# A change to a kernel

A Trainium2 kernel in raw Bass. Each change is traced through the code before it is run; then its result is given, and at the end why.

## The inputs

From the reference program:

~~~python
D_MODEL = 1024
BATCH = 1
SEQ = 2048
DEPTH = 1
CHUNK = 64
HEAD_DIM = 64
FOX_HEADS = 8
SWA_HEADS = 8
SWA_KV_HEADS = 2
WINDOW = 128
WINDOW_CHUNKS = WINDOW // CHUNK
Q_BLOCK = 128
FOX_WIDTH = FOX_HEADS * HEAD_DIM
SWA_WIDTH = SWA_HEADS * HEAD_DIM
SWA_KV_WIDTH = SWA_KV_HEADS * HEAD_DIM
SPLIT_SIZES = (FOX_WIDTH, FOX_WIDTH, FOX_WIDTH, FOX_HEADS, FOX_WIDTH,
               SWA_WIDTH, SWA_KV_WIDTH, SWA_KV_WIDTH, SWA_WIDTH,
               D_MODEL, D_MODEL)
D_IN = sum(SPLIT_SIZES)
EPS = 1e-6
NEG_INF = -1e30
kernel_name = "hybrid_fox_swa_gated_block"
_drawn_inputs = setup_inputs
def setup_inputs(seed: int = 0) -> dict:
    key = jax.random.key(seed)
    ks = jax.random.split(key, 16)
    f32 = jnp.float32
    nrm = lambda k, shape, s: jax.random.normal(k, shape, f32) * s
    return {
        "x": nrm(ks[0], (BATCH, SEQ, D_MODEL), 1.0),
        "c": nrm(ks[1], (BATCH, D_MODEL), 1.0),
        "w_ada": nrm(ks[2], (DEPTH, D_MODEL, 3 * D_MODEL), 0.5 * D_MODEL ** -0.5),
        "b_ada": nrm(ks[3], (DEPTH, 3 * D_MODEL), 0.01),
        "norm_g": 1.0 + nrm(ks[4], (DEPTH, D_MODEL), 0.02),
        "w_in": nrm(ks[5], (DEPTH, D_MODEL, D_IN), D_MODEL ** -0.5),
        "b_forget": jax.random.uniform(ks[6], (DEPTH, FOX_HEADS), f32, 1.0, 4.0),
        "fox_q_g": 1.0 + nrm(ks[7], (DEPTH, HEAD_DIM), 0.02),
        "fox_k_g": 1.0 + nrm(ks[8], (DEPTH, HEAD_DIM), 0.02),
        "w_o_fox": nrm(ks[9], (DEPTH, FOX_WIDTH, D_MODEL), FOX_WIDTH ** -0.5),
        "swa_q_g": 1.0 + nrm(ks[10], (DEPTH, HEAD_DIM), 0.02),
        "swa_k_g": 1.0 + nrm(ks[11], (DEPTH, HEAD_DIM), 0.02),
        "swa_sinks": nrm(ks[12], (DEPTH, SWA_HEADS), 0.5),
        "w_o_swa": nrm(ks[13], (DEPTH, SWA_WIDTH, D_MODEL), SWA_WIDTH ** -0.5),
        "w_out": nrm(ks[14], (DEPTH, D_MODEL, D_MODEL), D_MODEL ** -0.5),
    }
def setup_inputs(seed=0):
    import zlib
    import numpy as np
    out = dict(_drawn_inputs(seed))
    spreads = {}
    factors = {'b_ada': 8.0,
     'norm_g': 8.0,
     'fox_q_g': 8.0,
     'fox_k_g': 8.0,
     'swa_q_g': 8.0,
     'swa_k_g': 8.0,
     'swa_sinks': 8.0}
    for name, (base, spread) in spreads.items():
        noise = np.random.default_rng([zlib.crc32(name.encode()), seed]).standard_normal(out[name].shape)
        drawn = base * np.exp(spread * noise) if base else spread * noise
        out[name] = __import__('jax').numpy.asarray(drawn.astype(out[name].dtype))
    for name, factor in factors.items():
        out[name] = (out[name] * factor).astype(out[name].dtype)
    return out
~~~

## The kernel

This version passes the check below. Parts that the changes do not touch are left out, as marked.

~~~python
from contextlib import ExitStack
import math
import numpy as np
import concourse.bass as bass
from concourse import mybir
from concourse.alu_op_type import AluOpType as ALU
F32 = mybir.dt.float32
F32R = mybir.dt.float32r
BF16 = mybir.dt.bfloat16
ACT = mybir.ActivationFunctionType
AX = mybir.AxisListType
P = 128
D = 1024
S = 2048
KT = D // P
TT = S // P
HD = 64
FOX_H, SWA_H, KV_H = 8, 8, 2
FW, SW, KW = FOX_H * HD, SWA_H * HD, KV_H * HD
CHUNK = 64
COLS = 512
# ... lines 22 to 33 left out
R_Q, R_K, R_QB, R_KB = 0, FW, 2 * FW, 2 * FW + SW
class Steps:
    def __init__(self, eng, sem):
        self.eng, self.sem, self.n, self.local = eng, sem, 0, 0
# ... lines 38 to 42 left out
    def settle(self, ins):
        self.did(ins)
        self.eng.wait_ge(self.sem, self.n)
# ... lines 46 to 58 left out
    sb = lambda name, shape, dt=F32: ctx.enter_context(nc.sbuf_tensor(name, shape, dt))
    sem = lambda name: ctx.enter_context(nc.semaphore(name))
# ... lines 61 to 77 left out
        row = wada[0][0:1, :]
# ... lines 79 to 85 left out
        lo_dve, dve_steps = sem("p_lod"), sem("p_dve")
# ... lines 87 to 236 left out
def project(nc, io, keep, dram):
    ctx = ExitStack()
    sb = lambda name, shape, dt=F32: ctx.enter_context(nc.sbuf_tensor(name, shape, dt))
    sem = lambda name: ctx.enter_context(nc.semaphore(name))
    hTh, hTl = keep["hTh"], keep["hTl"]
    BANKS, ST, WG = 4, 4, 2
    NT = S // COLS
    N_NORM, N_Z, N_G = 3, 2, 2 * D // COLS
# ... lines 245 to 251 left out
    with ctx:
        wraw = keep["wraw"]
        Wh, Wl = sb("Wh", [P, KT, COLS], F32R), sb("Wl", [P, KT, COLS], F32R)
        st = [sb(f"st{k}", [P, COLS]) for k in range(ST)]
        qn = [sb(f"qn{k}", [P, COLS]) for k in range(2)]
        qThl = sb("qThl", [P, 4, COLS], F32R)
        qTh, qTl = [qThl[:, k, :] for k in range(2)], [qThl[:, 2 + k, :] for k in range(2)]
        sq = sb("sq", [P, COLS])
        var, sd, rs = sb("var", [P, 2, FOX_H]), sb("nsd", [P, 2, FOX_H]), sb("nrs", [P, 2, FOX_H])
# ... lines 261 to 272 left out
        bank = [ctx.enter_context(nc.psum_tensor(f"pj{k}", [P, COLS], F32)) for k in range(BANKS)]
# ... lines 274 to 281 left out
        qT_stored = [sem(f"j_qs{k}") for k in range(2)]
        st_dve, st_act = sem("j_std"), sem("j_sta")
        stored = [sem(f"j_st{k}") for k in range(ST)]
        vl_stored = [sem(f"j_vl{k}") for k in range(2)]
# ... lines 286 to 290 left out
        act_steps, dve_steps = sem("j_act"), sem("j_dve")
# ... lines 292 to 311 left out
        def _(sp):
            for n, name in enumerate(("fox_q_g", "fox_k_g", "swa_q_g", "swa_k_g")):
                sp.dma_start(gains[:, n, :], io[name].to_broadcast([P, HD])).then_inc(small_in, 16)
# ... lines 315 to 327 stand in the diff
                    if k >= WG:
# ... lines 329 to 349 stand in the diff
                    sp.wait_ge(st_dve, i * TT + (2 * TT + t + 1))
                    m, b = t // NT, t % NT
                    sp.dma_start(dram["z"][bass.ds(i * COLS + m * P, P), b * COLS:(b + 1) * COLS], st[t % ST][:]).then_inc(stored[t % ST], 16)
# ... lines 353 to 532 left out
        def _(dve):
# ... lines 534 to 536 left out
            steps = Steps(dve, dve_steps)
# ... lines 538 to 542 left out
            def split_low(g):
                for k in range(KT):
                    n = g * KT + k
                    dve.wait_ge(w_hi, n + 1)
# ... lines 547 to 555 stand in the diff
                by_head = lambda ap: ap[:, 0:w].rearrange("p (h d) -> p h d", d=HD)
                dve.wait_ge(sq_done, n + 1)
                steps.settle(nc.vector.tensor_reduce(var[:, u, 0:heads], by_head(sq), AX.X, ALU.add))
# ... lines 559 to 643 left out
def attend(nc, io, keep, dram):
    ctx = ExitStack()
    sb = lambda name, shape, dt=F32: ctx.enter_context(nc.sbuf_tensor(name, shape, dt))
    sem = lambda name: ctx.enter_context(nc.semaphore(name))
    yT, ident = keep["yT"], keep["ident"]
    JB = 4
    QW = S // JB
    GH = SWA_H // KV_H
# ... lines 652 to 654 left out
    steps = []
    first, last = {}, {}
# ... lines 657 to 663 left out
    NS = len(steps)
    blocks = sorted(last, key=lambda b: last[b])
    NBLK = len(blocks)
    number = {b: e for e, b in enumerate(blocks)}
    ends = {last[b]: e for e, b in enumerate(blocks)}
    def shape_of(n):
        kind, i, x = steps[n]
        if kind == "f":
# ... lines 672 to 678 stand in the diff
    for kind, starts in (("f", [(i, first["f", i]) for i in range(NB)]), ("s", [(t, first["s", 2 * t]) for t in range(TT)])):
        due = NS
        for i, start in reversed(starts):
            row = min(start - ROW_LEAD, due)
# ... lines 683 to 693 left out
    START = at[0]
    at_step = {n: [u for u, d in enumerate(at) if d == n] for n in range(START, NS)}
# ... lines 696 to 698 left out
    def when(due):
        table = {}
        for i, n in due:
            table.setdefault(max(n, START), []).append(i)
        return lambda n: table.get(n, ())
    row_step = lambda kind, i: at[row_item(kind, i)]
    k_due = when((h, START if h < 2 else last["f", (h - 2) * JB + 3] + 1) for h in range(FOX_H))
    q_due = when((i, START if i < NQ else last["f", i - NQ] + 1) for i in range(NB))
    v_due = when(((h, c), START if not h else last["f", h * JB - 1] - 15 + 4 * c + 4) for h in range(FOX_H) for c in range(JB))
    s_due = when((t, START if t < 2 else last["s", 2 * t - 3] + 1) for t in range(TT))
# ... lines 709 to 746 stand in the diff
        mask0 = PT[2][:, 2 * CHUNK:2 * CHUNK + P]
        dist = [(PT[0][:, 0:WIN], PT[0][:, WIN:2 * WIN]), (PT[1][:, 0:P], PT[1][:, P:2 * P]),
# ... lines 749 to 775 stand in the diff
            def load_q(i):
                h, j, u = i // JB, i % JB, i % NQ
# ... lines 778 to 807 stand in the diff
                    sp.wait_ge(y_done, e - NZ + 1)
                if kind == "f":
                    source = dram["z"][i // JB * HD:(i // JB + 1) * HD, i % JB * QW:(i % JB + 1) * QW]
                    tile = Z[e % NZ][0:HD, :]
                else:
                    t, g = i // 2, i % 2
                    source = dram["z"][FW + g * GH * HD:FW + (g + 1) * GH * HD, t * P:(t + 1) * P].rearrange("(h d) n -> d h n", d=HD)
                    tile = Z[e % NZ][0:HD, :].rearrange("d (h n) -> d h n", n=P)
                sp.dma_start(tile, source).then_inc(z_in[e % NZ], 16)
# ... lines 817 to 838 stand in the diff
                    load_k(h)
# ... lines 840 to 845 left out
                for e in z_due(n):
# ... lines 847 to 868 stand in the diff
            pool.memset(mask0, 0.0).then_inc(init, 1)
            pool.wait_ge(init, 1)
            pool.affine_select(out=mask0, in_=mask0, compare_op=ALU.is_ge, fill=NEG, base=0,
                               pattern=[[-1, P]], channel_multiplier=1).then_inc(init, 1)
# ... lines 873 to 886 stand in the diff
                                   ALU.subtract).then_inc(low_done, 1)
        @block.tensor
        def _(pe):
            def row_max(u):
# ... lines 891 to 894 left out
                if a is None and kind == "f":
                    pe.wait_ge(nmax_done, i + 1)
                    nc.tensor.transpose(bank[0:JB, 0:P], nmax[:, i % 2, :], ident[:]).then_inc(mx_done, 1)
                elif a is None:
                    pe.wait_ge(sink_exp, i + 1)
                    nc.tensor.transpose(bank[0:2 * SWA_H, 0:P], shift[:, i % 2].rearrange("p a h -> p (a h)"), ident[:]).then_inc(mx_done, 1)
# ... lines 901 to 909 stand in the diff
                    nc.tensor.matmul(bank[:, 0:w], Qa[i % NQ][0:HD + 2, a * P:(a + 1) * P], Ka[h % 2][0:HD + 2, c * QW:c * QW + w],
                                     start=True, stop=True).then_inc(mx_done, 1)
                else:
# ... lines 913 to 916 left out
                    off, h0 = s_off(i), a * GH + 2 * c
# ... lines 918 to 922 left out
            def score(n):
                kind, i, x = steps[n]
                if n >= NSC:
                    pe.wait_ge(exp_done, n - NSC + 1)
                bank = bank_s[n % NSC]
                if n == 0:
                    pe.wait_ge(bias_ready, 3 * SWA_H + 2)
# ... lines 930 to 936 stand in the diff
                    mm = nc.tensor.matmul(bank[:, 0:w], Kb[h % 2][:, keys], Qb[u][:, q], start=False, stop=not diagonal)
                    if diagonal:
                        mm = nc.tensor.matmul(bank[:, 0:P], maskr[:], identr[:], start=False, stop=True)
                else:
# ... lines 941 to 943 left out
                    heads = slice(g * GH, (g + 1) * GH)
                    rows, width, keys = (P, P, slice(CHUNK, WIN)) if x == "A" else (HD, CHUNK, slice(0, CHUNK))
# ... lines 946 to 948 left out
                    mm = nc.tensor.matmul(out, identr[0:rows, 0:rows], (biasA if x == "A" else biasB)[:, heads, :], start=False, stop=True)
                mm.then_inc(scored, 1)
            def gather(n):
                kind, i, x = steps[n]
                e = number[kind, i]
                out = bank_o[e % 2]
# ... lines 955 to 982 stand in the diff
                if 0 <= n + AHEAD < NS:
# ... lines 984 to 987 left out
        def _(act):
# ... lines 989 to 995 left out
            def exp(n):
                rows, w = shape_of(n)
# ... lines 998 to 1000 left out
                if n >= NP:
                    act.wait_ge(low_done, n - NP + 1)
                nc.scalar.activation(PT[n % NP][0:rows, 0:w], bank_s[n % NSC][0:rows, 0:w], ACT.Exp).then_inc(exp_done, 1)
            def cast(n):
                rows, w = shape_of(n)
# ... lines 1006 to 1021 stand in the diff
                    elif kind == "s" and (a, c) == (KV_H - 1, 1):
                        act.wait_ge(sink_added, i + 1)
                        nc.scalar.activation(shift[:, i % 2, 1], shift[:, i % 2, 1], ACT.Exp).then_inc(sink_exp, 1)
# ... lines 1025 to 1030 stand in the diff
            for k in range(2):
                nc.vector.memset(Ka[k][HD:HD + 4, :].bitcast(F32), 1.0).then_inc(cleared, 1)
            for k in range(2):
# ... lines 1034 to 1041 stand in the diff
            st.settle(nc.vector.memset(part_max[:], NEG))
            lo, hi = slice(0, HD), slice(HD, P)
# ... lines 1044 to 1054 left out
            def take(u):
# ... lines 1056 to 1058 left out
                    dve.wait_ge(bias_ready, 2)
                bank = bank_m[u % NMX]
# ... lines 1061 to 1071 stand in the diff
                    full = w if c < j else w - P
                    if full:
# ... lines 1074 to 1084 left out
                else:
                    off, h0 = s_off(i), a * GH + 2 * c
                    nc.vector.tensor_reduce(top[:, i % 2, h0:h0 + 2], bank[:, 0:2 * WIN].rearrange("p (h n) -> p h n", n=WIN)[:, :, off:],
                                            AX.X, ALU.max).then_inc(mx_read, 1)
                    if (a, c) == (KV_H - 1, 1):
                        dve.wait_ge(mx_read, u + 1)
                        if i >= 2:
# ... lines 1092 to 1130 stand in the diff
    w_in = [*early, *(ctx.enter_context(nc.semaphore(f"{tag}_win{k}")) for k in range(EARLY, RING))]
    w_hi, w_split = (ctx.enter_context(nc.semaphore(f"{tag}_{n}")) for n in ("whi", "wsplit"))
# ... lines 1133 to 1139 left out
    def high(act, k):
        act.wait_ge(w_in[k % RING], 16 * (k // RING + 1))
        nc.scalar.activation(Wh[:, k, :], ring[k % RING], ACT.Copy).then_inc(w_hi, 1)
    def low(dve, k):
# ... lines 1144 to 1146 left out
def merge(nc, io, keep, dram):
    ctx = ExitStack()
    sb = lambda name, shape, dt=F32: ctx.enter_context(nc.sbuf_tensor(name, shape, dt))
    sem = lambda name: ctx.enter_context(nc.semaphore(name))
    yT = keep["yT"]
# ... lines 1152 to 1164 left out
        load, high, low, w_split = split_rows(nc, ctx, "m", sources, ring, Wh, Wl)
# ... lines 1166 to 1253 left out
def output(nc, io, keep, dram, out):
    ctx = ExitStack()
    sb = lambda name, shape, dt=F32: ctx.enter_context(nc.sbuf_tensor(name, shape, dt))
    sem = lambda name: ctx.enter_context(nc.semaphore(name))
    yT = keep["yT"]
    N = 512
    with ctx:
# ... lines 1261 to 1267 left out
        load, high, low, w_split = split_rows(nc, ctx, "o", [io["w_out"][0, k * P:(k + 1) * P, :] for k in range(KT)], ring, Wh, Wl,
                                              keep["w_out_in"])
        gate_in, x_sem = sem("o_gate"), [sem(f"o_x{k}") for k in range(3)]
        m_hi, m_split, mm_done, scaled, added = sem("o_mhi"), sem("o_msplit"), sem("o_mm"), sem("o_scaled"), sem("o_added")
        stored = [sem(f"o_st{k}") for k in range(2)]
# ... lines 1273 to 1326 left out
        def _(dve):
# ... lines 1328 to 1335 left out
            for t in range(TT):
# ... lines 1337 to 1342 left out
                dve.wait_ge(scaled, t + 1)
                dve.wait_ge(x_sem[t % 3], 16 * (t // 3 + 1))
                nc.vector.tensor_tensor(o[t % 2][:], o[t % 2][:], x_in[t % 3][:], ALU.add).then_inc(added, 1)
# ... lines 1346 to 1359 stand in the diff
    }
    with ExitStack() as ctx:
        keep = {"ident": ctx.enter_context(nc.sbuf_tensor("ident", [P, P], F32)),
                "siluc": ctx.enter_context(nc.sbuf_tensor("siluc", [P, KT], F32))}
        with ExitStack() as early:
            keep["hTh"] = early.enter_context(nc.sbuf_tensor("hTh", [P, KT, S], F32R))
            keep["hTl"] = early.enter_context(nc.sbuf_tensor("hTl", [P, KT, S], F32R))
            keep["wraw"] = [early.enter_context(nc.sbuf_tensor(f"wraw{k}", [P, COLS], F32)) for k in range(RAW)]
            keep["w_in"] = [ctx.enter_context(nc.semaphore(f"w_in{k}")) for k in range(RAW)]
            condition_and_norm(nc, io, keep)
            project(nc, io, keep, dram)
        keep["yT"] = ctx.enter_context(nc.sbuf_tensor("yT", [P, KT, S], F32))
        attend(nc, io, keep, dram)
        keep["w_raw"] = [ctx.enter_context(nc.sbuf_tensor(f"w_raw{k}", [P, D], F32)) for k in range(2)]
# ... lines 1374 to 1392 left out
~~~

## The check

Each version is built for the chip and then run in the instruction-level simulator with its race detector on. The run must end, and the outputs must be finite and agree with the reference within bounds. A version can fail by a data race, a semaphore race, a deadlock, NaN or inf, wrong values, a read of memory that it has not written, or a refusal by the build. The simulator fills memory that was never written with NaN and refuses most reads of bytes that still belong to an earlier tile.

## Change 1, to the kernel above

~~~diff
--- before.py
+++ after.py
@@ -315,13 +315,12 @@
             with nc.allow_non_contiguous_dma(reason="columns of small vectors"):
                 sp.dma_start(bf[:], io["b_forget"].rearrange("a h -> h a")).then_inc(small_in, 16)
                 sp.dma_start(wf[:], io["w_in"][0, :, C_F:C_F + FOX_H].rearrange("(k p) n -> p k n", p=P)).then_inc(small_in, 16)
-            def store_norm(g, row0, heads):
+            def store_norm(g, row0, width, swapped):
                 for t in range(TT):
                     sp.wait_ge(qT_done, g * TT + t + 2 + 1)
-                    for side, tile in (("qkh", qTh[t % 2].bitcast(F32)), ("qkl", qTl[t % 2].bitcast(F32))):
-                        sp.dma_start(dram[side][bass.ds(row0, heads * HD), t * P:(t + 1) * P]
-                                     .rearrange("(b p) n -> p b n", p=P),
-                                     tile[:, 0:heads * HD].rearrange("p (b n) -> p b n", n=P)
+                    for side, tile in enumerate((qTl, qTh) if swapped else (qTh, qTl)):
+                        sp.dma_start(dram["qk"][row0:row0 + width, side, t * P:(t + 1) * P].rearrange("(b p) n -> p b n", p=P),
+                                     tile[t % 2][:, 0:width].bitcast(F32).rearrange("p (b n) -> p b n", n=P)
                                      ).then_inc(qT_stored[t % 2], 16)
             def load_gate(k0):
                 for k in (k0, k0 + 1):
@@ -329,21 +328,24 @@
                         sp.wait_ge(g_mm, k - WG + 1)
                     sp.dma_start(wg[k % WG][:], io["w_ada"][0, k * P:(k + 1) * P, 2 * D:3 * D]).then_inc(wg_in[k % WG], 16)
             load_gate(0)
-            with sp.Fori(0, N_NORM) as i:
-                store_norm(i, i * COLS + R_Q, FOX_H)
+            for g, row0 in enumerate((R_Q, R_K, R_QB)):
+                store_norm(g, row0, FW, row0 == R_K)
             load_gate(2)
             for t in range(TT):
                 sp.wait_ge(qT_done, N_NORM * TT + t + 2 + 1)
-                for side, tile in (("qkh", qTh[t % 2].bitcast(F32)), ("qkl", qTl[t % 2].bitcast(F32))):
-                    sp.dma_start(dram[side][R_KB:R_KB + KW, t * P:(t + 1) * P], tile[:, 0:P]).then_inc(qT_stored[t % 2], 16)
+                for side, tile in enumerate((qTl, qTh)):
+                    sp.dma_start(dram["qk"][R_KB:R_KB + KW, side, t * P:(t + 1) * P], tile[t % 2][:, 0:P].bitcast(F32)
+                                 ).then_inc(qT_stored[t % 2], 16)
                 sp.wait_ge(st_dve, t + 1)
-                sp.dma_start(dram["v"][t * P:(t + 1) * P, :, FW:FW + KW], st[t % ST][:, 0:2 * KW].rearrange("p (s n) -> p s n", n=KW)
+                sp.dma_start(dram["v"][t * P:(t + 1) * P, FOX_H:, :], st[t % ST][:, 0:2 * KW].rearrange("p (g n) -> p g n", n=2 * HD)
                              ).then_inc(stored[t % ST], 16)
             load_gate(4)
             for t in range(TT):
                 sp.wait_ge(st_dve, TT + t + 1)
-                sp.dma_start(dram["v"][t * P:(t + 1) * P, 0, 0:FW], st[t % ST][:]).then_inc(stored[t % ST], 16)
-                sp.dma_start(dram["v"][t * P:(t + 1) * P, 1, 0:FW], qn[t % 2][:]).then_inc(vl_stored[t % 2], 16)
+                low, high = (dram["v"][t * P:(t + 1) * P, 0:FOX_H, half * HD:(half + 1) * HD] for half in range(2))
+                by_head = lambda tile: tile[:].rearrange("p (h d) -> p h d", d=HD)
+                sp.dma_start(high, by_head(st[t % ST])).then_inc(stored[t % ST], 16)
+                sp.dma_start(low, by_head(qn[t % 2])).then_inc(vl_stored[t % 2], 16)
             load_gate(6)
             with sp.Fori(0, N_Z) as i:
                 for t in range(TT):
@@ -547,9 +549,10 @@
                     nc.vector.tensor_tensor(Wl[:, k, :], wraw[k % RAW][:], Wh[:, k, :].bitcast(F32),
                                             ALU.subtract).then_inc(w_split, 1)
             def values(t):
-                low = st[t % ST][:, KW:2 * KW].bitcast(F32R)
-                steps.settle(nc.vector.tensor_copy(st[t % ST][:, 0:KW].bitcast(F32R), bank[t % BANKS][:, KW:2 * KW]))
-                steps.settle(nc.vector.tensor_tensor(low, bank[t % BANKS][:, KW:2 * KW], st[t % ST][:, 0:KW], ALU.subtract))
+                low, high = (st[t % ST][:, 0:2 * KW].rearrange("p (g s n) -> p s g n", g=KV_H, n=HD)[:, half] for half in range(2))
+                value = bank[t % BANKS][:, KW:2 * KW].rearrange("p (g n) -> p g n", n=HD)
+                steps.settle(nc.vector.tensor_copy(high.bitcast(F32R), value))
+                steps.settle(nc.vector.tensor_tensor(low.bitcast(F32R), value, high, ALU.subtract))
             def normalise(g, t, heads, gain, copy_v):
                 w, u = heads * HD, t % 2
                 n = g * TT + t
@@ -672,7 +675,7 @@
             return P, (i % JB + 1) * QW - max(x * P, i % JB * QW)
         return (P, GH * P) if x == "A" else (HD, GH * CHUNK)
     NSC, NMX, NP, NPH = 3, 3, 3, 4
-    NQ, NZ, NOY, NR = 4, 3, 4, 2
+    NQ, NZ = 4, 3
     AHEAD = 3
     TILE_LEAD, ROW_LEAD, SPACING = 14, 11, 0.8
     timed = []
@@ -709,38 +712,41 @@
     z_due = when((e, START if e < NZ else last[blocks[e - NZ]] + 2) for e in range(NBLK))
     row_store = when(((kind, i), row_step(kind, i) + 2) for kind, n in (("f", NB), ("s", TT)) for i in range(n))
     row_load = when(((kind, i), row_step(kind, i) + 3) for kind, n in (("f", NB), ("s", TT)) for i in range(n))
+    batches, e0 = [], 0
+    for size in [8] * 7 + [4, 2, 2]:
+        batches.append((e0, size))
+        e0 += size
+    closes = [last[blocks[e + size - 1]] for e, size in batches]
     sum_store = when((e, last[b] + 2) for e, b in enumerate(blocks))
-    sum_load = when((e, last[b] + 3) for e, b in enumerate(blocks))
-    inv_store = when((e, last[b] + 7) for e, b in enumerate(blocks))
-    inv_load = when((e, last[b] + 8) for e, b in enumerate(blocks))
-    invert_at = when((e, last[b] + 6) for e, b in enumerate(blocks))
-    scale_at = when((e, last[b] + 11) for e, b in enumerate(blocks))
-    TAIL = 12
+    sum_load = when((k, n + 4) for k, n in enumerate(closes))
+    invert_at = when((k, n + 6) for k, n in enumerate(closes))
+    inv_store = when((k, n + 7) for k, n in enumerate(closes))
+    inv_load = when((k, n + 9) for k, n in enumerate(closes))
+    scale_at = when(((k, e), n + 11 + m) for k, n in enumerate(closes) for m, e in enumerate(range(batches[k][0], sum(batches[k]))))
+    TAIL = 14
     with ctx:
         Ka, Kb = ([sb(f"{n}{k}", [P, S], F32R) for k in range(2)] for n in ("Ka", "Kb"))
         Qa, Qb = ([sb(f"{n}{k}", [P, QW], F32R) for k in range(NQ)] for n in ("Qa", "Qb"))
-        Vh, Vl = sb("Vh", [P, TT, P], F32R), sb("Vl", [P, TT, HD], F32R)
+        V = sb("V", [P, TT, 3 * HD], F32R)
         PT = [sb(f"PT{k}", [P, QW]) for k in range(NP)]
         Ph, Pl = ([sb(f"{n}{k}", [P, QW], F32R) for k in range(NPH)] for n in ("Ph", "Pl"))
-        Z = [sb(f"Z{k}", [HD + 1, QW]) for k in range(NZ)]
-        OY = [sb(f"OY{k}", [HD + 1, QW]) for k in range(NOY)]
-        R0 = sb("biasB_R0", [P, QW], F32R)
-        biasB = R0[0:HD, :].rearrange("p (h n) -> p h n", n=CHUNK)
-        R = [R0[HD:P, :].bitcast(F32), sb("R1", [HD, QW])[:]]
-        pick, rs = sb("pick", [HD + 4, P], F32R)[:], sb("rs", [16, NOY, 32])
+        Z = [sb(f"Z{k}", [P, QW]) for k in range(NZ)]
+        sums = [Z[k][96:97, :] for k in range(NZ)]
+        R = sb("R", [P, 4, QW])
+        pick, rs = sb("pick", [HD + 4, P], F32R)[:], sb("rs", [P, 32])
         biasM = sb("biasM", [P, SWA_H, WIN], F32R)
-        biasA = sb("biasA", [P, SWA_H, P], F32R)
+        biasA, biasB = sb("biasA", [P, SWA_H, P], F32R), sb("biasB", [HD, SWA_H, CHUNK], F32R)
         QBa, QBb = ([sb(f"{n}{k}", [P, SWA_H, P], F32R) for k in range(2)] for n in ("QBa", "QBb"))
         KBa, KBb = ([sb(f"{n}{k}", [P, KV_H, WIN], F32R) for k in range(2)] for n in ("KBa", "KBb"))
-        VAh, VAl = ([sb(f"{n}{k}", [P, KV_H, w], F32R) for k in range(2)] for n, w in (("VAh", P), ("VAl", HD)))
-        VBh, VBl = ([sb(f"{n}{k}", [HD, KV_H, w], F32R) for k in range(2)] for n, w in (("VBh", P), ("VBl", HD)))
+        VA = [sb(f"VA{k}", [P, KV_H, 3 * HD], F32R) for k in range(2)]
+        VB = [sb(f"VB{k}", [HD, KV_H, 3 * HD], F32R) for k in range(2)]
         identr, maskr = sb("identr", [P, P], F32R), sb("maskr", [P, P], F32R)
         part_max, nmax = sb("part_max", [P, TT, JB + 1]), sb("nmax", [P, 2, JB])
         sinks, sinks_neg = sb("sinks", [P, SWA_H]), sb("sinks_neg", [P, SWA_H])
         top, shift = sb("top", [P, 2, SWA_H]), sb("shift", [P, 2, 2, SWA_H])
-        rows_ = sb("shift_rows", [P, 3, P], F32R)
-        frow = [[rows_[32 * k:32 * k + JB, side, :] for side in range(2)] for k in range(NQ)]
-        srow = [[rows_[64 * k + 32 * side:64 * k + 32 * side + 2 * SWA_H, 2, :] for side in range(2)] for k in range(2)]
+        rows_ = sb("shift_rows", [P, 4, P], F32R)
+        frow = [rows_[32 * k:32 * k + JB, 0:2, :] for k in range(NQ)]
+        srow = [rows_[32 * k:32 * k + 2 * SWA_H, 2:4, :] for k in range(2)]
         bank_s = [ctx.enter_context(nc.psum_tensor(f"sc{k}", [P, QW], F32)) for k in range(NSC)]
         bank_m = [ctx.enter_context(nc.psum_tensor(f"mx{k}", [P, QW], F32)) for k in range(NMX)]
         bank_o = [ctx.enter_context(nc.psum_tensor(f"ot{k}", [P, QW], F32)) for k in range(2)]
@@ -749,27 +755,24 @@
                 (PT[2][0:HD, 0:CHUNK], PT[2][0:HD, CHUNK:2 * CHUNK])]
         k_in, s_in = ([sem(f"a_{n}{k}") for k in range(2)] for n in ("k", "s"))
         q_in, z_in = [sem(f"a_q{k}") for k in range(NQ)], [sem(f"a_z{k}") for k in range(NZ)]
-        v_in, r_in = [sem(f"a_v{k}") for k in range(JB)], [sem(f"a_r{k}") for k in range(NOY)]
-        frow_out, srow_out, sum_out, inv_out = (sem("a_" + n) for n in ("frowo", "srowo", "sumo", "invo"))
+        v_in, sum_out = [sem(f"a_v{k}") for k in range(JB)], [sem(f"a_so{k}") for k in range(NZ)]
+        frow_out, srow_out, inv_out, r_in = (sem("a_" + n) for n in ("frowo", "srowo", "invo", "r"))
         init, ready, sink_in, dist_ready, bias_ready = (sem("a_" + n) for n in ("init", "ready", "sinkin", "dist", "bias"))
-        scored, exp_done, cast_act, low_done, pv_done = (sem("a_" + n) for n in ("sc", "exp", "casta", "low", "pv"))
+        scored, exp_done, cast_done, low_done, pv_done = (sem("a_" + n) for n in ("sc", "exp", "cast", "low", "pv"))
         mx_done, mx_read, nmax_done, row_hi, srow_hi = (sem("a_" + n) for n in ("mx", "mxr", "nmax", "rowh", "srowh"))
         cleared, sink_added, sink_exp = sem("a_clr"), sem("a_sadd"), sem("a_sexp")
-        y_done, inverted, scaled, dve_steps = sem("a_y"), sem("a_inv"), sem("a_scl"), sem("a_dve")
+        y_done, sum_copied, inverted, scaled, dve_steps = (sem("a_" + n) for n in ("y", "sumc", "inv", "scl", "dve"))
         block = ctx.enter_context(nc.Block())
-        s_total = lambda t: 16 * sum((8 if x == 0 else 10) + 2 * (x < t) for x in range(t % 2, t + 1, 2))
+        s_total = lambda t: 16 * sum((5 if x == 0 else 6) + 2 * (x < t) for x in range(t % 2, t + 1, 2))
         s_off = lambda t: 0 if t else CHUNK
-        def cast_arrived(eng, n):
-            eng.wait_ge(cast_act, n + 1)
         @block.sync
         def _(sp):
             def load_k(h):
                 u, rows = h % 2, slice(R_K + h * HD, R_K + (h + 1) * HD)
                 if h >= 2:
                     sp.wait_ge(scored, last["f", (h - 2) * JB + 3] + 1)
-                sp.dma_start(Ka[u][0:HD, :].bitcast(F32), dram["qkh"][rows, :]).then_inc(k_in[u], 16)
-                sp.dma_start(Kb[u][0:HD, :].bitcast(F32), dram["qkh"][rows, :]).then_inc(k_in[u], 16)
-                sp.dma_start(Kb[u][HD:P, :].bitcast(F32), dram["qkl"][rows, :]).then_inc(k_in[u], 16)
+                sp.dma_start(Ka[u][0:HD, :].bitcast(F32), dram["qk"][rows, 1, :]).then_inc(k_in[u], 16)
+                sp.dma_start(Kb[u][:].bitcast(F32), dram["qk"][rows, :, :].rearrange("d s n -> (d s) n")).then_inc(k_in[u], 16)
                 if h < 2:
                     sp.wait_ge(cleared, h + 1)
                 sp.dma_start(Ka[u][HD:HD + 2, :].bitcast(F32), dram["f"][h]).then_inc(k_in[u], 16)
@@ -778,30 +781,28 @@
                 rows, cols = slice(R_Q + h * HD, R_Q + (h + 1) * HD), slice(j * QW, (j + 1) * QW)
                 if i >= NQ:
                     sp.wait_ge(scored, last["f", i - NQ] + 1)
-                sp.dma_start(Qa[u][0:HD, :].bitcast(F32), dram["qkh"][rows, cols]).then_inc(q_in[u], 16)
-                sp.dma_start(Qb[u][0:HD, :].bitcast(F32), dram["qkl"][rows, cols]).then_inc(q_in[u], 16)
-                sp.dma_start(Qb[u][HD:P, :].bitcast(F32), dram["qkh"][rows, cols]).then_inc(q_in[u], 16)
+                sp.dma_start(Qa[u][0:HD, :].bitcast(F32), dram["qk"][rows, 0, cols]).then_inc(q_in[u], 16)
+                sp.dma_start(Qb[u][:].bitcast(F32), dram["qk"][rows, :, cols].rearrange("d s n -> (d s) n")).then_inc(q_in[u], 16)
             def load_v(h, c):
                 if h:
                     sp.wait_ge(pv_done, last["f", h * JB - 1] - 15 + 4 * c + 4)
-                rows, cols = slice(c * QW, (c + 1) * QW), slice(h * HD, (h + 1) * HD)
-                for side, tile in enumerate((Vh, Vl)):
-                    sp.dma_start(tile[:, c * JB:(c + 1) * JB, 0:HD].bitcast(F32),
-                                 dram["v"][rows, side, cols].rearrange("(t p) n -> p t n", p=P)).then_inc(v_in[c], 16)
+                rows = slice(c * QW, (c + 1) * QW)
+                sp.dma_start(V[:, c * JB:(c + 1) * JB, 0:P].bitcast(F32), dram["v"][rows, h, :].rearrange("(t p) n -> p t n", p=P)
+                             ).then_inc(v_in[c], 16)
             def load_s(t):
                 u, off, tok = t % 2, s_off(t), slice(t * P, (t + 1) * P)
                 if t >= 2:
                     sp.wait_ge(pv_done, last["s", 2 * t - 3] + 1)
-                q = [dram[n][R_QB:R_QB + SW, tok].rearrange("(h d) n -> d h n", d=HD) for n in ("qkh", "qkl")]
-                k = [dram[n][R_KB:R_KB + KW, t * P - CHUNK + off:(t + 1) * P].rearrange("(g d) n -> d g n", d=HD) for n in ("qkh", "qkl")]
-                for tile, source in ((QBa[u][0:HD], q[0]), (QBb[u][0:HD], q[1]), (QBb[u][HD:P], q[0]),
-                                     (KBa[u][0:HD, :, off:], k[0]), (KBb[u][0:HD, :, off:], k[0]), (KBb[u][HD:P, :, off:], k[1])):
+                q = dram["qk"][R_QB:R_QB + SW, :, tok].rearrange("(h d) s n -> s d h n", d=HD)
+                q_pairs = dram["qk"][R_QB:R_QB + SW, :, tok].rearrange("(h d) s n -> (d s) h n", d=HD)
+                k = dram["qk"][R_KB:R_KB + KW, :, t * P - CHUNK + off:(t + 1) * P]
+                for tile, source in ((QBa[u][0:HD], q[0]), (QBb[u][:], q_pairs),
+                                     (KBa[u][0:HD, :, off:], k.rearrange("(g d) s n -> s d g n", d=HD)[1]),
+                                     (KBb[u][:, :, off:], k.rearrange("(g d) s n -> (d s) g n", d=HD))):
                     sp.dma_start(tile.bitcast(F32), source).then_inc(s_in[u], 16)
-                for side, (a, b) in enumerate(((VAh, VBh), (VAl, VBl))):
-                    v = dram["v"][:, side, FW:FW + KW].rearrange("s (g n) -> s g n", n=HD)
-                    sp.dma_start(a[u][:, :, 0:HD].bitcast(F32), v[tok]).then_inc(s_in[u], 16)
-                    if t:
-                        sp.dma_start(b[u][:, :, 0:HD].bitcast(F32), v[t * P - CHUNK:t * P]).then_inc(s_in[u], 16)
+                sp.dma_start(VA[u][:, :, 0:P].bitcast(F32), dram["v"][tok, FOX_H:, :]).then_inc(s_in[u], 16)
+                if t:
+                    sp.dma_start(VB[u][:, :, 0:P].bitcast(F32), dram["v"][t * P - CHUNK:t * P, FOX_H:, :]).then_inc(s_in[u], 16)
             def load_z(e):
                 kind, i = blocks[e]
                 if e >= NZ:
@@ -817,22 +818,18 @@
             def store_rows(kind, i):
                 sp.wait_ge(mx_read, mx_after(kind, i))
                 if kind == "f":
-                    for side in range(2):
-                        sp.dma_start(dram["shift_a"][i, side].rearrange("(t n) -> t n", n=P),
-                                     frow[i % NQ][side].bitcast(F32)).then_inc(frow_out, 16)
+                    sp.dma_start(dram["shift_a"][i].rearrange("s (t n) -> t s n", n=P), frow[i % NQ].bitcast(F32)).then_inc(frow_out, 16)
                 else:
-                    for side in range(2):
-                        sp.dma_start(dram["shift_b"][i, side], srow[i % 2][side].bitcast(F32)).then_inc(srow_out, 16)
+                    sp.dma_start(dram["shift_b"][i], srow[i % 2].bitcast(F32)).then_inc(srow_out, 16)
             def load_rows(kind, i):
                 if kind == "f":
-                    sp.wait_ge(frow_out, 32 * (i + 1))
+                    sp.wait_ge(frow_out, 16 * (i + 1))
                     sp.dma_start(Qa[i % NQ][HD + 2:HD + 4, :].bitcast(F32), dram["shift_a"][i]).then_inc(q_in[i % NQ], 16)
                 else:
-                    sp.wait_ge(srow_out, 32 * (i + 1))
+                    sp.wait_ge(srow_out, 16 * (i + 1))
                     for k in range(2):
-                        sp.dma_start(QBa[i % 2][HD + 2 * k:HD + 2 * k + 2, :, :].bitcast(F32).rearrange("a h n -> a (h n)"),
-                                     dram["shift_b"][i, :, k * SWA_H:(k + 1) * SWA_H, :].rearrange("a r n -> a (r n)")
-                                     ).then_inc(s_in[i % 2], 16)
+                        sp.dma_start(QBa[i % 2][HD + 2 * k:HD + 2 * k + 2, :, :].bitcast(F32),
+                                     dram["shift_b"][i, k * SWA_H:(k + 1) * SWA_H].rearrange("h s n -> s h n")).then_inc(s_in[i % 2], 16)
             sp.dma_start(sinks[:], io["swa_sinks"].to_broadcast([P, SWA_H])).then_inc(sink_in, 16)
             for n in range(START, NS + TAIL):
                 for h in k_due(n):
@@ -847,22 +844,29 @@
                     load_z(e)
                 for kind, i in row_load(n):
                     load_rows(kind, i)
-                for e in sum_load(n):
-                    sp.wait_ge(sum_out, 16 * (e + 1))
-                    sp.dma_start(rs[:, e % NOY, :], dram["sums"][e].rearrange("(a n) -> a n", n=32)).then_inc(r_in[e % NOY], 16)
-                for e in inv_load(n):
-                    sp.wait_ge(inv_out, 16 * (e + 1))
-                    if e >= NR:
-                        sp.wait_ge(scaled, e - NR + 1)
-                    sp.dma_start(R[e % NR], dram["inv"][e:e + 1].to_broadcast([HD, QW])).then_inc(r_in[e % NOY], 16)
+                for k in sum_load(n):
+                    e0, size = batches[k]
+                    for e in range(sum(batches[k]) - min(size, NZ), sum(batches[k])):
+                        sp.wait_ge(sum_out[e % NZ], 16 * (e // NZ + 1))
+                    if k:
+                        sp.wait_ge(scaled, e0)
+                    sp.dma_start(rs[0:16 * size, :], dram["sums"][e0:e0 + size].rearrange("e (a n) -> (e a) n", n=32)).then_inc(r_in, 16)
+                for k in inv_load(n):
+                    e0, size = batches[k]
+                    sp.wait_ge(inv_out, 16 * (k + 1))
+                    for half in range(2):
+                        rows = dram["inv"][e0:e0 + size].rearrange("(i k) n -> k i n", k=2)[half]
+                        sp.dma_start(R[half * HD:(half + 1) * HD, 0:size // 2, :],
+                                     rows.unsqueeze(0).to_broadcast([HD, size // 2, QW])).then_inc(r_in, 16)
                 for kind, i in row_store(n):
                     store_rows(kind, i)
                 for e in sum_store(n):
-                    sp.wait_ge(y_done, e + 1)
-                    sp.dma_start(dram["sums"][e:e + 1], OY[e % NOY][HD:HD + 1, :]).then_inc(sum_out, 16)
-                for e in inv_store(n):
-                    sp.wait_ge(inverted, e + 1)
-                    sp.dma_start(dram["inv"][e].rearrange("(a n) -> a n", n=32), rs[:, e % NOY, :]).then_inc(inv_out, 16)
+                    sp.wait_ge(sum_copied, e + 1)
+                    sp.dma_start(dram["sums"][e:e + 1], sums[e % NZ]).then_inc(sum_out[e % NZ], 16)
+                for k in inv_store(n):
+                    e0, size = batches[k]
+                    sp.wait_ge(inverted, k + 1)
+                    sp.dma_start(dram["inv"][e0:e0 + size].rearrange("e (a n) -> (e a) n", n=32), rs[0:16 * size, :]).then_inc(inv_out, 16)
         @block.gpsimd
         def _(pool):
             as_int = lambda t: t.bitcast(mybir.dt.int32)
@@ -873,14 +877,14 @@
             pool.iota(as_int(dist[0][0]), pattern=[[-1, WIN]], base=CHUNK, channel_multiplier=1).then_inc(init, 1)
             pool.iota(as_int(dist[1][0]), pattern=[[1, P]], base=0, channel_multiplier=-1).then_inc(init, 1)
             pool.iota(as_int(dist[2][0]), pattern=[[1, CHUNK]], base=CHUNK, channel_multiplier=-1).then_inc(init, 1)
-            pool.memset(Vh[:, :, HD:P].bitcast(F32), 1.0).then_inc(ready, 1)
+            pool.memset(V[:, :, P:3 * HD].bitcast(F32), 1.0).then_inc(ready, 1)
             for k in range(2):
-                pool.memset(VAh[k][:, :, HD:P].bitcast(F32), 1.0).then_inc(ready, 1)
-                pool.memset(VBh[k][:, :, HD:P].bitcast(F32), 1.0).then_inc(ready, 1)
+                pool.memset(VA[k][:, :, P:3 * HD].bitcast(F32), 1.0).then_inc(ready, 1)
+                pool.memset(VB[k][:, :, P:3 * HD].bitcast(F32), 1.0).then_inc(ready, 1)
             for n in range(NS):
                 rows, w = shape_of(n)
                 pool.wait_ge(exp_done, n + 1)
-                cast_arrived(pool, n)
+                pool.wait_ge(cast_done, n + 1)
                 if n >= NPH:
                     pool.wait_ge(pv_done, n - NPH + 1)
                 pool.tensor_tensor(Pl[n % NPH][0:rows, 0:w], PT[n % NP][0:rows, 0:w], Ph[n % NPH][0:rows, 0:w].bitcast(F32),
@@ -901,9 +905,9 @@
                 elif kind == "f":
                     h, j = i // JB, i % JB
                     if a == 0 and c == 0:
-                        pe.wait_ge(q_in[i % NQ], 64 * (i // NQ) + 48)
+                        pe.wait_ge(q_in[i % NQ], 48 * (i // NQ) + 32)
                         if j == 0:
-                            pe.wait_ge(k_in[h % 2], 64 * (h // 2 + 1))
+                            pe.wait_ge(k_in[h % 2], 48 * (h // 2 + 1))
                         if i < NQ:
                             pe.wait_ge(ready, 12)
                     w = min(QW, (JB * j + a + 1) * P - c * QW)
@@ -930,7 +934,7 @@
                 if kind == "f":
                     h, j, u = i // JB, i % JB, i % NQ
                     if x == 0:
-                        pe.wait_ge(q_in[u], 64 * (i // NQ + 1))
+                        pe.wait_ge(q_in[u], 48 * (i // NQ + 1))
                     q0, diagonal = max(x * P, j * QW), x >= j * JB
                     w, keys, q = (j + 1) * QW - q0, slice(x * P, (x + 1) * P), slice(q0 - j * QW, QW)
                     nc.tensor.matmul(bank[:, 0:w], Ka[h % 2][0:HD + 4, keys], Qa[u][0:HD + 4, q], start=True, stop=False)
@@ -955,28 +959,28 @@
                 opening, closing = n == first[kind, i], n == last[kind, i]
                 if opening and e >= 2:
                     pe.wait_ge(y_done, e - 1)
+                    pe.wait_ge(sum_copied, e - 1)
                 rows, w = shape_of(n)
                 high, low = Ph[n % NPH][0:rows, 0:w], Pl[n % NPH][0:rows, 0:w]
                 if kind == "f":
                     h, j = i // JB, i % JB
                     if x % JB == 0 and x >= j * JB:
-                        pe.wait_ge(v_in[x // JB], 32 * (h + 1))
+                        pe.wait_ge(v_in[x // JB], 16 * (h + 1))
                     part = lambda rows: out[rows, QW - w:QW]
-                    v_high, v_low = Vh[:, x, :], Vl[:, x, :]
+                    values = V[:, x, :]
                 else:
                     t, g = i // 2, i % 2
                     width = P if x == "A" else CHUNK
                     part = lambda rows: out[rows, :].rearrange("p (h n) -> p h n", n=P)[:, :, 0:width]
-                    v_high, v_low = ((VAh, VAl) if x == "A" else (VBh, VBl))
-                    v_high, v_low = v_high[t % 2][:, g, :], v_low[t % 2][:, g, :]
+                    values = (VA if x == "A" else VB)[t % 2][:, g, :]
                     high, low = (v.rearrange("p (h n) -> p h n", n=width) for v in (high, low))
                     if opening:
                         nc.tensor.matmul(part(slice(0, P)), pick, QBa[t % 2][0:HD + 4, g * GH:(g + 1) * GH, :], start=True, stop=False)
-                cast_arrived(pe, n)
-                nc.tensor.matmul(part(slice(0, P)), v_high, high, start=opening and kind == "f", stop=False)
-                nc.tensor.matmul(part(slice(0, HD)), v_low, high, start=False, stop=False)
+                pe.wait_ge(cast_done, n + 1)
+                nc.tensor.matmul(part(slice(0, P)), values[:, HD:3 * HD], high, start=opening and kind == "f", stop=False)
+                nc.tensor.matmul(part(slice(0, HD)), values[:, 0:HD], high, start=False, stop=False)
                 pe.wait_ge(low_done, n + 1)
-                nc.tensor.matmul(part(slice(0, P)), v_high, low, start=False, stop=closing).then_inc(pv_done, 1)
+                nc.tensor.matmul(part(slice(0, P)), values[:, HD:3 * HD], low, start=False, stop=closing).then_inc(pv_done, 1)
             for n in range(START, NS):
                 for u in at_step[n]:
                     row_max(u)
@@ -1006,16 +1010,21 @@
                 act.wait_ge(exp_done, n + 1)
                 if n >= NPH:
                     act.wait_ge(pv_done, n - NPH + 1)
-                nc.scalar.activation(Ph[n % NPH][0:rows, 0:w], PT[n % NP][0:rows, 0:w], ACT.Copy).then_inc(cast_act, 1)
+                nc.scalar.activation(Ph[n % NPH][0:rows, 0:w], PT[n % NP][0:rows, 0:w], ACT.Copy).then_inc(cast_done, 1)
             def high_row(u):
                 kind, i = items[u][:2]
                 act.wait_ge(mx_done, u + 1)
                 if kind == "f":
-                    nc.scalar.activation(frow[i % NQ][0], bank_m[u % NMX][0:JB, 0:P], ACT.Copy).then_inc(row_hi, 1)
+                    nc.scalar.activation(frow[i % NQ][:, 0, :], bank_m[u % NMX][0:JB, 0:P], ACT.Copy).then_inc(row_hi, 1)
                 else:
-                    nc.scalar.activation(srow[i % 2][0], bank_m[u % NMX][0:2 * SWA_H, 0:P], ACT.Copy).then_inc(srow_hi, 1)
-            for n in range(START, NS):
-                for u in at_step[n]:
+                    nc.scalar.activation(srow[i % 2][:, 0, :], bank_m[u % NMX][0:2 * SWA_H, 0:P], ACT.Copy).then_inc(srow_hi, 1)
+            def copy_sums(e):
+                act.wait_ge(pv_done, last[blocks[e]] + 1)
+                if e >= NZ:
+                    act.wait_ge(sum_out[e % NZ], 16 * (e // NZ))
+                nc.scalar.activation(sums[e % NZ], bank_o[e % 2][HD:HD + 1, :], ACT.Copy).then_inc(sum_copied, 1)
+            for n in range(START, NS + 1):
+                for u in at_step.get(n, ()):
                     kind, i, a, c = items[u]
                     if a is None:
                         high_row(u)
@@ -1025,6 +1034,8 @@
                 if 0 <= n + AHEAD < NS:
                     exp(n + AHEAD)
                     cast(n + AHEAD)
+                if n - 1 in ends:
+                    copy_sums(ends[n - 1])
         @block.vector
         def _(dve):
             st = Steps(dve, dve_steps)
@@ -1034,8 +1045,6 @@
                 nc.vector.memset(KBa[k][HD:HD + 2, :, :].bitcast(F32), 1.0).then_inc(ready, 1)
             for k in range(NQ):
                 nc.vector.memset(Qa[k][HD:HD + 2, :].bitcast(F32), 1.0).then_inc(ready, 1)
-            for k in range(NZ):
-                nc.vector.memset(Z[k][HD:HD + 1, :], 1.0)
             st.settle(nc.vector.memset(pick.bitcast(F32), 0.0))
             st.settle(nc.vector.memset(pick[HD:HD + 4, HD:P].bitcast(F32), 1.0))
             nc.vector.memset(pick[HD:HD + 2, HD:P].bitcast(F32), 0.0).then_inc(ready, 1)
@@ -1061,11 +1070,11 @@
                 if a is None:
                     if kind == "f":
                         dve.wait_ge(row_hi, i + 1)
-                        (hi, lo), rows = frow[i % NQ], JB
+                        row, rows = frow[i % NQ], JB
                     else:
                         dve.wait_ge(srow_hi, i + 1)
-                        (hi, lo), rows = srow[i % 2], 2 * SWA_H
-                    nc.vector.tensor_tensor(lo, bank[0:rows, 0:P], hi.bitcast(F32), ALU.subtract).then_inc(mx_read, 1)
+                        row, rows = srow[i % 2], 2 * SWA_H
+                    nc.vector.tensor_tensor(row[:, 1, :], bank[0:rows, 0:P], row[:, 0, :].bitcast(F32), ALU.subtract).then_inc(mx_read, 1)
                 elif kind == "f":
                     j, t = i % JB, i % JB * JB + a
                     w = min(QW, (t + 1) * P - c * QW)
@@ -1092,39 +1101,43 @@
                             dve.wait_ge(mx_done, mx_after("s", i - 2))
                         st.settle(nc.vector.scalar_tensor_tensor(shift[:, i % 2, 0], top[:, i % 2], -1.0, sinks_neg[:], ALU.mult, ALU.min))
                         nc.vector.tensor_tensor(shift[:, i % 2, 1], shift[:, i % 2, 0], sinks[:], ALU.add).then_inc(sink_added, 1)
+            def out_of(e):
+                kind, i = blocks[e]
+                if kind == "f":
+                    h, j = i // JB, i % JB
+                    return (yT[h % 2 * HD:h % 2 * HD + HD, h // 2, j * QW:(j + 1) * QW],)
+                t, g = i // 2, i % 2
+                return tuple(yT[odd * HD:(odd + 1) * HD, 4 + 2 * g:6 + 2 * g, t * P:(t + 1) * P] for odd in range(2))
+            def parts_of(e, ap):
+                if blocks[e][0] == "f":
+                    return (ap,)
+                return tuple(ap.rearrange("d (h n) -> d h n", n=P)[:, odd:GH:2, :] for odd in range(2))
             def collect(e):
                 dve.wait_ge(z_in[e % NZ], 16 * (e // NZ + 1))
-                if e >= NOY:
-                    dve.wait_ge(scaled, e - NOY + 1)
                 dve.wait_ge(pv_done, last[blocks[e]] + 1)
-                nc.vector.tensor_tensor(OY[e % NOY][:], bank_o[e % 2][0:HD + 1, :], Z[e % NZ][:], ALU.mult).then_inc(y_done, 1)
-            def invert(e):
-                dve.wait_ge(r_in[e % NOY], 32 * (e // NOY) + 16)
-                nc.vector.reciprocal(rs[:, e % NOY, :], rs[:, e % NOY, :]).then_inc(inverted, 1)
-            def scale(e):
-                kind, i = blocks[e]
-                dve.wait_ge(r_in[e % NOY], 32 * (e // NOY + 1))
-                if kind == "f":
-                    h, j = i // JB, i % JB
-                    last_op = nc.vector.tensor_tensor(yT[h % 2 * HD:h % 2 * HD + HD, h // 2, j * QW:(j + 1) * QW], OY[e % NOY][0:HD, :],
-                                                      R[e % NR], ALU.mult)
-                else:
-                    t, g = i // 2, i % 2
-                    by_head = lambda ap: ap.rearrange("d (h n) -> d h n", n=P)
-                    for odd in range(2):
-                        last_op = nc.vector.tensor_tensor(yT[odd * HD:(odd + 1) * HD, 4 + 2 * g:6 + 2 * g, t * P:(t + 1) * P],
-                                                          by_head(OY[e % NOY][0:HD, :])[:, odd:GH:2, :],
-                                                          by_head(R[e % NR])[:, odd:GH:2, :], ALU.mult)
+                for out, y, z in zip(out_of(e), parts_of(e, bank_o[e % 2][0:HD, :]), parts_of(e, Z[e % NZ][0:HD, :])):
+                    last_op = nc.vector.tensor_tensor(out, y, z, ALU.mult)
+                last_op.then_inc(y_done, 1)
+            def invert(k):
+                rows = 16 * batches[k][1]
+                dve.wait_ge(r_in, 48 * k + 16)
+                nc.vector.reciprocal(rs[0:rows, :], rs[0:rows, :]).then_inc(inverted, 1)
+            def scale(k, e):
+                half, m = e % 2, (e - batches[k][0]) // 2
+                dve.wait_ge(r_in, 48 * (k + 1))
+                dve.wait_ge(y_done, e + 1)
+                for out, r in zip(out_of(e), parts_of(e, R[half * HD:(half + 1) * HD, m, :])):
+                    last_op = nc.vector.tensor_tensor(out, out, r, ALU.mult)
                 last_op.then_inc(scaled, 1)
             for n in range(START, NS + TAIL):
                 for u in at_step.get(n, ()):
                     take(u)
                 if n - 1 in ends:
                     collect(ends[n - 1])
-                for e in invert_at(n):
-                    invert(e)
-                for e in scale_at(n):
-                    scale(e)
+                for k in invert_at(n):
+                    invert(k)
+                for k, e in scale_at(n):
+                    scale(k, e)
 def split_rows(nc, ctx, tag, sources, ring, Wh, Wl, early=()):
     RING = len(ring)
     EARLY = len(early)
@@ -1346,14 +1359,13 @@
 def build(nc, io, out):
     scratch = lambda name, shape: nc.dram_tensor(name, shape, F32).ap()
     dram = {
-        "qkh": scratch("qkh_scratch", [2 * FW + SW + KW, S]),
-        "qkl": scratch("qkl_scratch", [2 * FW + SW + KW, S]),
-        "v": scratch("v_scratch", [S, 2, FW + KW]),
+        "qk": scratch("qk_scratch", [2 * FW + SW + KW, 2, S]),
+        "v": scratch("v_scratch", [S, FOX_H + KV_H, 2 * HD]),
         "z": scratch("z_scratch", [FW + SW, S]),
         "g": scratch("g_scratch", [2 * D, S]),
         "f": scratch("f_scratch", [FOX_H, 2, S]),
         "shift_a": scratch("shift_a", [FOX_H * 4, 2, COLS]),
-        "shift_b": scratch("shift_b", [TT, 2, 2 * SWA_H, P]),
+        "shift_b": scratch("shift_b", [TT, 2 * SWA_H, 2, P]),
         "sums": scratch("sums", [FOX_H * 8, COLS]),
         "inv": scratch("inv", [FOX_H * 8, COLS]),
         "gate": scratch("gate_scratch", [1, D]),
~~~

### Trace

1. The hunks, in order.
   - Projection stores move from `qkh`/`qkl` to `qk` with a side axis, swapped for K. `v` becomes `[S, 10, 128]`.
   - `values` reorders the local V columns.
   - `NOY` and `NR` go. Batches of blocks appear, and `TAIL` is 14.
   - Tiles: `V`, `VA` and `VB` are merged; `Z` becomes `[P, QW]` with `sums` at partition 96; `R` is `[P, 4, QW]`; `rs` is `[P, 32]`; `rows_` has 4 planes.
   - Semaphores: `sum_out` per slot, single `r_in`, `sum_copied`. New counts for `k_in`, `q_in`, `v_in` and `s_total`.
   - ScalarE gets `copy_sums`. VectorE writes `yT` in `collect` and rescales it in place.

2. Do the qk sides pair correctly? Q and QB rows store side 0 = high, side 1 = low. K, KB store side 0 = low, side 1 = high. `"d s n -> (d s) n"` puts partition 2d+s in `Kb` and `Qb`. Row 2d multiplies k_low by q_high, and row 2d+1 multiplies k_high by q_low. `Ka` reads index 1 and `Qa` index 0, both high. `load_s` takes `[0]` for q, `[1]` for k and the same pairs. The loop rows 0, 512, 1024 equal the old `i * COLS + R_Q`. Each t still gives two `qT_stored` increments. The products are the same set as before.

3. V layout. In DRAM each head holds low in 0:64 and high in 64:128. Fox stores `high` from `st` and `low` from `qn`, as sides 0 and 1 were. Local `values` writes s=1 as high and s=0 as low inside each g, and 2*2*64 = 256 columns equals `2 * KW`. On chip, `values[:, HD:3 * HD]` is high then ones, so output rows 0:64 carry values and 64:128 the sum; `values[:, 0:HD]` is low. The ones at `P:3 * HD` are disjoint from DMA columns 0:P. `ready` stays 5 + 2 + 4 + 1 = 12, since the removed Z memset had no increment.

4. DMA counts. `k_in` gets Ka, Kb, f: 48. `q_in` gets Qa, Qb, rows: 48, with 32 before rows. `v_in` gets 16. `s_in` for t=0: four plus VA = 5; otherwise 6, plus 2 row loads. For t=2: 5+2+6 = 13 DMAs, which `s_total` gives. Row stores are one DMA, matching `16 * (i + 1)`. The `shift_b` shapes `[16, 2, 128]` and `"h s n -> s h n"` agree on both sides. Closed.

5. Can a row tile be overwritten before its store ends? For `frow[i % NQ]`, the Q load of block i waits for the scores of i-4, which needed `q_in` including rows, issued after `frow_out`. `row_max` of i waits for that load. `srow` follows the same chain through `s_in` and `pv_done`. Planes 0:2 and 2:4 do not overlap.

6. Is `copy_sums` in PSUM conflict with `collect`? ScalarE reads partition 64, quadrant 2; VectorE reads 0:64, quadrants 0 and 1, of the same bank. The Trainium skill's PSUM page says different quadrants of one bank may be accessed together. TensorE cannot reopen it: opening e waits `y_done` and `sum_copied` at e-1, covering block e-2.

7. Does the sum slot recycle safely? e=3 waits `sum_out[0] >= 16`, the store of e=0. SP stores e after `sum_copied >= e + 1`. The Z loads touch rows 0:64 only, so partition 96 is free of them. Each slot has only one store in flight, so no other increment fills a count. Step `NS` is included for the last copy.

8. Batches: 7*8+4+2+2 = 64 blocks. Batch 0 load waits e=5,6,7: slots 2,0,1 at 32, 48, 48. Slot 0 has e=0,3,6, so 48 is complete. Batch 7 (56..59) waits 57,58,59, all slots. Batch 9 waits 62 and 63, exactly its members.

9. Reuse of `rs` and `R`. `sum_load(k)` waits `scaled >= e0`: every earlier scale finished, which implies `r_in` at 48k, hence `inv_load` and its `inv_out` wait. So `rs` and `R` are idle. In batch k, `r_in` goes to 48k+16, then 48k+48 after `inverted` and `inv_out`; neither wait can be met by another batch. e0 is always even, so `half = e % 2` and `m` match `"(i k) n -> k i n"`.

10. Can SP block before issuing `inv_load(k-1)`? That would need closes 5 steps apart or fewer. The exact interleaving is in left-out lines. Fox blocks have 4, 8, 12, 16 steps, and the `-15 + 4 * c` arithmetic has each j=3 block contiguous. With one local block per fox block, the final gaps would be about 16, 14 and 18; the tail batches then have `inv_load` at +9 before the next load at +18 or later. The last scale is at NS+11, below NS+14. The printed lines show no cycle.

11. PE opening at step L+1 right after a close at L: ScalarE first does `exp(L+4)` and `cast(L+4)`. The cast needs `pv_done` L+1, already reached, and the exp needs the score and the low of L+1, neither needing that gather. No cycle.

12. Operand legality of `scale`: for a local block, `yT[odd * HD...]` and `R[half * HD...]` start in different quadrants for one odd. The Trainium skill's Vector page says the back end compares starts for `tensor_tensor`. The passing version multiplied `OY` at partition 0 by `R0[HD:P]` at 64, the same kind of operand pair, and was accepted by this check. As for the hang clause, in a local block with half=1 the first op is the unequal one, and the second starts at quadrant 2 and is held. With half=0 the second op is the unequal one. The next scale with first input in quadrant 2 and no hold would have half=1, so its second read is in quadrant 2, not 0. The suspicion stays a small residue.

13. In-place `yT`: `scale` waits `y_done >= e + 1` before reading what `collect` wrote. Regions differ by block. SBUF per partition: old OY 8192 + R0 2048 + R1 2048 + rs 512 + rows 1536 = 14336; new R 8192 + biasB 2048 + rs 128 + rows 2048 = 12416, with V, VA and VB equal and Z's bytes unchanged. Space shrinks.

14. Forecast: no fault is followed to an end. The riskiest new access is the overwrite of single-buffered `rs` and `R`, closed by `sp.wait_ge(scaled, e0)`. The remaining doubts are the unseen block order and the cross-quadrant inputs. A pass is expected.

Verdict before the run: it passes the check (chance of passing: 80 in 100).

### Result

The version passed the check. It also gave the right result on a Trainium2 chip.

## Why change 1 passed

A near version failed with a semaphore race:

~~~text
SemaphoreRace: SP (I-6883) increments semaphore 196:a_r from 432 to 448 and is not ordered after DVE (I-17321)'s wait for it >= 432, which can be met by SP (I-6875) (incremented it to 416), SP (I-6876) (incremented it to 432) and also by SP (I-6876) (incremented it to 432) and this update: on hardware the wait may pass after either.
~~~

From that version to this one:

~~~diff
--- before.py
+++ after.py
@@ -849,10 +849,10 @@
                     for e in range(sum(batches[k]) - min(size, NZ), sum(batches[k])):
                         sp.wait_ge(sum_out[e % NZ], 16 * (e // NZ + 1))
+                    if k:
+                        sp.wait_ge(scaled, e0)
                     sp.dma_start(rs[0:16 * size, :], dram["sums"][e0:e0 + size].rearrange("e (a n) -> (e a) n", n=32)).then_inc(r_in, 16)
                 for k in inv_load(n):
                     e0, size = batches[k]
                     sp.wait_ge(inv_out, 16 * (k + 1))
-                    if k:
-                        sp.wait_ge(scaled, e0)
                     for half in range(2):
                         rows = dram["inv"][e0:e0 + size].rearrange("(i k) n -> k i n", k=2)[half]
~~~

The riskiest place is the single counter `r_in`, which takes 16 from a batch's sum load and 32 from its two `R` loads. `invert(k)` waits for `48 * k + 16`, and `scale(k, e)` waits for `48 * (k + 1)`. The second wait is sound only if each later increment is ordered after it or after the increments that it counts. The line that ensures this is `sp.wait_ge(scaled, e0)`, placed before the `rs` load: batch k's sum load is issued only after every block of earlier batches is scaled, and each of those scales sits behind its own `r_in` wait.

The near version put that wait after the sum load, before the `R` loads. Its message shows the effect. A VectorE wait for 432 = 48 * 9, the scale wait of batch 8, could be met by the increments to 416 and 432, or by the one to 432 together with the next increment to 448. The step from 432 to 448 is batch 9's sum load, since 48 * 9 + 16 = 448. A DMA's 16 arrives in parts and completion is not FIFO, as the Trainium skill's DMA page states, so that load could fill the count while an `R` load is unfinished. The rule comes from the message and that page.

The trace in hindsight. Step 9 decided it: it named `sp.wait_ge(scaled, e0)` and the counts 48k+16 and 48k+48, and concluded that neither wait "can be met by another batch", which is the near version's fault.

Step 7 holds in "Each slot has only one store in flight": SP issues the store of e+3 after `sum_copied`, and the copy of e+3 first waits for the store of e.

Step 10 rested on left-out block order and guessed gaps; the pass settles that no deadlock occurs. Step 12 left the cross-quadrant inputs of `scale` as a residue; the run on a Trainium2 chip gave the right result, so no hang occurred there. Step 13 sums part of the space; the build accepted it.

To carry over. When several DMAs of successive batches share one semaphore, check that each later batch's first DMA is issued only after every wait on the earlier count has passed or the increments which that wait counts have all arrived, not merely before the buffer it overwrites is reused.
